# A change to a kernel

A Trainium2 kernel in Tile. Each change is traced through the code before it is run; then its result is given, and at the end why.

## The inputs

From the reference program:

~~~python
D_MODEL = 1024
BATCH = 1
SEQ = 256
DEPTH = 2
PLE_DIM = 256
N_EVEN = (DEPTH + 1) // 2
N_ODD = DEPTH // 2
DA_HEADS = 4
DA_HEAD_DIM = 64
DA_V_DIM = 2 * DA_HEAD_DIM
DA_QK_WIDTH = DA_HEADS * 2 * DA_HEAD_DIM
DA_WIDTH = DA_HEADS * DA_V_DIM
ROPE_THETA = 500000.0
ROT_DIM = DA_HEAD_DIM // 4
Q_BLOCK = 128
SC_WIDTH = 512
SC_WIDTH_CONV = 3
EVEN_IN_WIDTH = 3 * DA_QK_WIDTH // 2 * 2 // 2 * 0 + DA_QK_WIDTH * 2 + DA_WIDTH + 3 * SC_WIDTH
GM_WIDTH = D_MODEL
GM_GROUPS = 8
GM_GROUP_CH = GM_WIDTH // GM_GROUPS
GM_CHUNK = 128
D_FF = 2816
N_EXPERTS = 8
TOP_K = 2
MOE_BLOCK = 256
RMS_EPS = 1e-6
LN_EPS = 1e-5
kernel_name = "hybrid_diffattn_shortconv_gmlp_moe_ple"
_drawn_inputs = setup_inputs
def setup_inputs(seed: int = 0) -> dict:
    key = jax.random.key(seed)
    ks = list(jax.random.split(key, 40))
    cnt = [0]
    def nk():
        cnt[0] += 1
        return ks[cnt[0] - 1]
    def nrm(shape, scale):
        return scale * jax.random.normal(nk(), shape, jnp.float32)
    def gain(shape):
        return 1.0 + nrm(shape, 0.05)
    x = nrm((BATCH, SEQ, D_MODEL), 1.0)
    p = nrm((DEPTH, BATCH, SEQ, PLE_DIM), 1.0)
    positions = (jax.random.randint(nk(), (BATCH, 1), 0, 1024, jnp.int32)
                 + jnp.arange(SEQ, dtype=jnp.int32)[None, :])
    dsc = D_MODEL ** -0.5
    return {
        "x": x,
        "p": p,
        "positions": positions,
        "ln_mix": gain((DEPTH, D_MODEL)),
        "ln_ffn": gain((DEPTH, D_MODEL)),
        "ln_ple": gain((DEPTH, D_MODEL)),
        "a_w_in": nrm((N_EVEN, D_MODEL, EVEN_IN_WIDTH), dsc),
        "a_lambda": nrm((N_EVEN, 4, DA_HEAD_DIM), 0.1),
        "a_subln": gain((N_EVEN, DA_V_DIM)),
        "a_conv_w": nrm((N_EVEN, SC_WIDTH, SC_WIDTH_CONV), SC_WIDTH_CONV ** -0.5),
        "a_w_out": nrm((N_EVEN, DA_WIDTH + SC_WIDTH, D_MODEL), (DA_WIDTH + SC_WIDTH) ** -0.5),
        "ffn_w1": nrm((N_EVEN, D_MODEL, D_FF), dsc),
        "ffn_w3": nrm((N_EVEN, D_MODEL, D_FF), dsc),
        "ffn_w2": nrm((N_EVEN, D_FF, D_MODEL), D_FF ** -0.5),
        "c_w_in": nrm((N_ODD, D_MODEL, 2 * GM_WIDTH), dsc),
        "c_ln_g": gain((N_ODD, GM_WIDTH)),
        "c_ln_b": nrm((N_ODD, GM_WIDTH), 0.02),
        "c_w_s": nrm((N_ODD, GM_GROUPS, GM_CHUNK, GM_CHUNK), GM_CHUNK ** -0.5),
        "c_b_s": 1.0 + nrm((N_ODD, GM_GROUPS, GM_CHUNK), 0.1),
        "c_w_out": nrm((N_ODD, GM_WIDTH, D_MODEL), GM_WIDTH ** -0.5),
        "router_w": nrm((N_ODD, D_MODEL, N_EXPERTS), dsc),
        "moe_w1": nrm((N_ODD, N_EXPERTS, D_MODEL, D_FF), dsc),
        "moe_w3": nrm((N_ODD, N_EXPERTS, D_MODEL, D_FF), dsc),
        "moe_w2": nrm((N_ODD, N_EXPERTS, D_FF, D_MODEL), D_FF ** -0.5),
        "ple_gate": nrm((DEPTH, D_MODEL, D_MODEL), dsc),
        "ple_proj": nrm((DEPTH, PLE_DIM, D_MODEL), PLE_DIM ** -0.5),
        "final_norm": gain((D_MODEL,)),
    }
def setup_inputs(seed=0):
    import zlib
    import numpy as np
    out = dict(_drawn_inputs(seed))
    spreads = {}
    factors = {'ln_ple': 3.459, 'c_ln_b': 4.948, 'c_ln_g': 3.056}
    for name, (base, spread) in spreads.items():
        noise = np.random.default_rng([zlib.crc32(name.encode()), seed]).standard_normal(out[name].shape)
        drawn = base * np.exp(spread * noise) if base else spread * noise
        out[name] = jnp.asarray(drawn.astype(out[name].dtype))
    for name, factor in factors.items():
        out[name] = (out[name] * factor).astype(out[name].dtype)
    return out
~~~

## The kernel

This version passes the check below. Parts that the changes do not touch are left out, as marked.

~~~python
import math
from contextlib import ExitStack
import numpy as np
import concourse.bass as bass
import concourse.tile as tile
from concourse import mybir
from concourse._compat import with_exitstack
F32 = mybir.dt.float32
F32R = mybir.dt.float32r
BF = mybir.dt.bfloat16
I32 = mybir.dt.int32
U32 = mybir.dt.uint32
ET = mybir.EngineType
AF = mybir.ActivationFunctionType
ALU = mybir.AluOpType
AX = mybir.AxisListType
PSUM = bass.MemoryType.PSUM
P = 128
D = 1024
F = 2816
NE = 8
CAP = 128
SLICES = [384] * 6 + [256] * 2
SOFF = [sum(SLICES[:i]) for i in range(len(SLICES))]
NSL = len(SLICES)
RAWC = 3072
CVC = 1536
RAWA, RAWB = 4, 3
CVA, CVB = 4, 1
PARTS = [[(0, 512), (512, 512)], [(1024, 512), (1536, 512)], [(2048, 384), (2432, 384)]]
NPT = len(PARTS)
def first_of(s):
    return PARTS[s][0][0]
def wide(s):
    return sum(w for _, w in PARTS[s])
class Stream:
    def __init__(self, nc, raws, cvs, cols=RAWC, fixed=None):
        self.nc, self.raws, self.cvs, self.cols, self.fixed = nc, raws, cvs, cols, fixed
        self.specs, self.loaded, self.n_load = [], [], 0
        self.chunks, self.ready, self.n_conv = [], [], 0
        self.cur, self.pos, self.n_use = None, 0, 0
        self.spare = {}
        self.base, self.ahead, self.parts, self.stop = 0, len(cvs), 1, None
    def add(self, parts, lens):
        i = len(self.specs)
        self.specs.append(parts)
        off = 0
        for n in lens:
            self.chunks.append((i, off, n))
            off += n
    def rows(self, units, cut=0):
        total = sum(u[3] for u in units)
        room = total % self.cols or self.cols
        i = 0
        while i < len(units):
            j, n = i, 0
            while j < len(units) and n < room:
                n += units[j][3]
                j += 1
            assert n == room
            parts, off, a = [], 0, i
            while a < j:
                b = a + 1
                while b < j and units[b][0] is units[a][0] and units[b][2:] == units[a][2:] \
                        and units[b][1] == units[b - 1][1] + 1:
                    b += 1
                w, k, c0, n1 = units[a]
                src = w[k * P:(k + b - a) * P, c0:c0 + n1].rearrange("(k p) f -> p k f", p=P)
                parts.append((off, n1, b - a, src))
                off += n1 * (b - a)
                a = b
            m, q, u = -(-room // CVC), room // 512, 512
            if cut and j == len(units):
                m = cut
            if room % 512:
                q, u = room // 384, 384
            self.add(parts, [(q // m + (x < q % m)) * u for x in range(m)])
            i, room = j, self.cols
    def slab(self, w, s):
        n = SLICES[s]
        kk = min(8, self.cols // n)
        for k in range(0, 8, kk):
            src = w[k * P:(k + kk) * P, SOFF[s]:SOFF[s] + n].rearrange("(k p) f -> p k f", p=P)
            self.add([(0, n, kk, src)], [4 * n, 4 * n] if kk == 8 else [kk * n])
    def prefetch(self, most=99):
        depth = len(self.fixed[0]) if self.fixed else sum(n for _, n in self.raws)
        while self.n_load < len(self.specs):
            if self.n_load in self.spare:
                self.loaded.append((self.n_load, self.spare[self.n_load]))
                self.n_load += 1
                continue
            if sum(i not in self.spare for i, _ in self.loaded) >= min(depth, most):
                return
            if self.fixed:
                t = self.fixed[0][self.n_load % depth]
            else:
                q = (self.n_load - self.base - sum(self.base <= i < self.n_load for i in self.spare)) % depth
                pool = self.raws[0][0] if q < self.raws[0][1] else self.raws[1][0]
                t = pool.tile([P, RAWC], F32, tag="raw", name="raw")
            for off, w, m, src in self.specs[self.n_load]:
                self.nc.sync.dma_start(t[:, off:off + w * m].rearrange("p (k f) -> p k f", k=m), src)
            self.loaded.append((self.n_load, [(0, t)]))
            self.n_load += 1
    def set_aside(self, ti, tiles):
        (off, w, m, src), = self.specs[ti]
        assert off == 0 and m == len(tiles)
        for i, t in enumerate(tiles):
            self.nc.sync.dma_start(t, src[:, i])
        self.spare[ti] = [(i * w, t) for i, t in enumerate(tiles)]
    def convert(self):
        while self.n_conv < min(self.stop or len(self.chunks), self.n_use + self.ahead):
# ... lines 112 to 114 left out
            base, raw = [u for u in raw if u[0] <= off][-1]
            if self.fixed:
                hi, lo = self.fixed[1]
            else:
                cp = self.cvs[self.n_conv % len(self.cvs)]
                hi = cp.tile([P, CVC], F32R, tag="whi", name="whi")
                lo = cp.tile([P, CVC], F32R, tag="wlo", name="wlo")
            m = self.parts if n % (256 * self.parts) == 0 else 1
            for i in range(m):
                a, b = n * i // m, n * (i + 1) // m
# ... lines 125 to 127 left out
            self.n_conv += 1
            if self.n_conv == len(self.chunks) or self.chunks[self.n_conv][0] != ti:
                self.loaded.pop(0)
                self.prefetch()
    def take(self, n):
        if self.cur is None or self.pos == self.cur[2]:
            self.convert()
            self.cur, self.pos = self.ready.pop(0), 0
            self.n_use += 1
        hi, lo, m = self.cur
        o = self.pos
        self.pos += n
        assert self.pos <= m
        return hi[:, o:o + n], lo[:, o:o + n]
@with_exitstack
def decoder_trunk(ctx: ExitStack, tc: tile.TileContext, x, p, positions, ln_mix, ln_ffn, ln_ple, a_w_in,
                  a_lambda, a_subln, a_conv_w, a_w_out, ffn_w1, ffn_w3, ffn_w2, c_w_in, c_ln_g, c_ln_b,
                  c_w_s, c_b_s, c_w_out, router_w, moe_w1, moe_w3, moe_w2, ple_gate, ple_proj, final_norm,
                  out, stop=None):
    nc = tc.nc
    V, S, T, G = nc.vector, nc.scalar, nc.tensor, nc.gpsimd
    cst = ctx.enter_context(tc.tile_pool(name="cst", bufs=1))
    smp = ctx.enter_context(tc.tile_pool(name="smp", bufs=4))
    ohp = ctx.enter_context(tc.tile_pool(name="ohp", bufs=2))
    sop = ctx.enter_context(tc.tile_pool(name="sop", bufs=1))
    psp = ctx.enter_context(tc.tile_pool(name="psp", bufs=4, space=PSUM))
    rawp = ctx.enter_context(tc.tile_pool(name="rawp", bufs=RAWA))
    cvp = ctx.enter_context(tc.tile_pool(name="cvp", bufs=CVA))
    t4p = ctx.enter_context(tc.tile_pool(name="t4p", bufs=12))
    scope = ExitStack()
    ctx.enter_context(scope)
    cvp2 = scope.enter_context(tc.tile_pool(name="cvp2", bufs=CVB)) if CVB else None
    big = [scope.enter_context(tc.tile_pool(name="t4b", bufs=8))]
    fixed = {}
    def t4(shape=(P, 1024), dt=F32, name="t4"):
        if name in fixed:
            return fixed[name]
        return t4p.tile(list(shape), dt, tag="t4", name=name)
    def tb4(shape=(P, 1024), dt=F32, name="tb4"):
        if big[0] is None:
            return t4(shape, dt, name)
        return big[0].tile(list(shape), dt, tag="tb4", name=name)
    def bank(name="bank", g="B"):
        return psp.tile([P, 512], F32, tag="bank" + g, name=name)
    def sm(n=1, dt=F32, name="s"):
        return smp.tile([P, n], dt, tag=f"s{n}{dt}", name=name)
    def bcast(src, n, off=0):
        return bass.AP(tensor=src.tensor, offset=src.offset + off, ap=[[0, P], [1, n]])
    h = cst.tile([P, 2, D], F32, name="h")
    xs = x[0].rearrange("(t p) d -> p t d", p=P)
    def gain(src, i, eng=nc.gpsimd):
        t = t4(name="gain")
        eng.dma_start(t, bcast(src, D, i * D))
        return t
    g_row = t4(name="grow")
    nc.sync.dma_start(g_row[0:1], ln_mix[0:1])
    for sl in (slice(0, 512), slice(512, 1024)):
        nc.sync.dma_start(h[:, 0, sl], xs[:, 0, sl])
    st = Stream(nc, [(rawp, RAWA)], [cvp] * CVA + [cvp2] * CVB)
    wi = a_w_in[0]
    CQK, CV, CB, CC, CH = 0, 1024, 1536, 2048, 2560
    st.rows([(wi, 0, CQK, 1024)])
    st.rows([(wi, k, CQK, 1024) for k in range(1, 8)] + [(wi, k, c, 512) for c in (CV, CC, CH, CB) for k in range(8)])
    wo = a_w_out[0]
    st.rows([(wo, k, 0, 1024) for k in (4, 5, 6, 7, 0, 1, 2, 3)])
    pp0, pg0, ci, co = ple_proj[0], ple_gate[0], c_w_in[0], c_w_out[0]
    pp1, pg1 = ple_proj[1], ple_gate[1]
    st.rows([(pp0, k, 0, 1024) for k in range(2)])
    for s in range(NSL):
        st.slab(ffn_w1[0], s)
        st.slab(ffn_w3[0], s)
    w2f = ffn_w2[0]
    st.rows([(w2f, k, 0, 1024) for k in range(22)])
    st.rows([(pg0, k, 0, 1024) for k in range(8)])
    for c in (1024, 0):
        st.rows([(ci, k, c, 1024) for k in range(8)])
    st.rows([(co, k, 0, 1024) for k in range(8)])
    steps = [(e, s) for e in range(NE) for s in range(NPT)]
    m1 = [moe_w1[0, e] for e in range(NE)]
    m3 = [moe_w3[0, e] for e in range(NE)]
    m2 = [moe_w2[0, e] for e in range(NE)]
    beside = []
    def up_rows(e, s):
        return [(w, k, first_of(s), wide(s)) for w in (m1[e], m3[e]) for k in range(8)]
    def down_rows(e, s, n=D):
        return [(m2[e], first_of(s) // P + j, c, n) for c in range(0, D, n) for j in range(wide(s) // P)]
    def add_steps():
        st.rows(up_rows(0, 0))
        for e in range(NE):
            st.rows(up_rows(e, 1) + down_rows(e, 0), 0 if e else 3)
            if not e:
                beside.append(len(st.specs) - 1)
            st.rows(up_rows(e, 2))
            if e < NE - 1:
                st.rows(down_rows(e, 1) + up_rows(e + 1, 0))
                st.rows(down_rows(e, 2))
            else:
                st.rows(down_rows(e, 1))
                st.rows(down_rows(e, 2, 512))
    def add_again(stream, e):
        def one(w, k, c, n):
            stream.add([(0, n, 1, w[k * P:(k + 1) * P, c:c + n].rearrange("(k p) f -> p k f", p=P))], [n])
        for s in range(NPT + 1):
            if s < NPT:
                for w in (m1[e], m3[e]):
                    for k in range(8):
                        for c, n in PARTS[s]:
                            one(w, k, c, n)
            if s:
                for j in range(wide(s - 1) // P):
                    for c in (0, 512):
                        one(m2[e], first_of(s - 1) // P + j, c, 512)
    moe_tile, moe_chunk = len(st.specs), len(st.chunks)
    add_steps()
    st.parts = 2
    st.rows([(pp1, k, 0, 1024) for k in range(2)])
    st.rows([(pg1, k, 0, 1024) for k in range(8)])
    st.prefetch(1)
    nc.sync.dma_start(h[:, 1], xs[:, 1])
    st.prefetch(2)
    pos_i = cst.tile([P, 2], I32, name="pos_i")
    nc.sync.dma_start(pos_i, positions.rearrange("o (t p) -> p (o t)", p=P))
    lam_in = cst.tile([P, 256], F32, name="lam_in")
    nc.sync.dma_start(lam_in, bcast(a_lambda, 256))
    subl = cst.tile([P, 1], F32, name="subl")
    nc.sync.dma_start(subl, a_subln.rearrange("o p -> p o"))
    cw = cst.tile([P, 4, 3], F32, name="cw")
    nc.sync.dma_start(cw, a_conv_w[0].rearrange("(j p) w -> p j w", p=P))
    rw = cst.tile([P, 8, NE], F32, name="rw")
    nc.sync.dma_start(rw, router_w[0].rearrange("(k p) e -> p k e", p=P))
    st.prefetch()
    jp = t4((P, P), name="jp")
    G.iota(jp, pattern=[[1, P]], base=0, channel_multiplier=-1, allow_small_or_imprecise_dtypes=True)
    iota = cst.tile([P, P], F32, name="iota")
    G.iota(iota, pattern=[[1, P]], base=0, channel_multiplier=0, allow_small_or_imprecise_dtypes=True)
    ident = cst.tile([P, P], F32, name="ident")
    V.tensor_scalar(ident, jp, 0.0, None, op0=ALU.is_equal)
    before = cst.tile([P, P], BF, name="before")
    V.tensor_scalar(before, jp, 0.0, None, op0=ALU.is_gt)
    identb = cst.tile([P, P], BF, name="identb")
    V.tensor_scalar(identb, jp, 0.0, None, op0=ALU.is_equal)
    maskb = cst.tile([P, P], BF, name="maskb")
    V.tensor_scalar(maskb, jp, 0.0, -1e30, op0=ALU.is_gt, op1=ALU.mult)
    onesf = t4((1, P), name="onesf")
    V.memset(onesf, 1.0)
    rbc = cst.tile([P, 256], F32, name="rbc")
    ones = cst.tile([P, P], BF, name="ones")
    V.memset(ones, 1.0)
    mhalf = cst.tile([P, 4], F32, name="mhalf")
    V.memset(mhalf, -0.5)
    euler = cst.tile([P, 1], F32, name="euler")
    V.memset(euler, math.e)
    def rstd_of(ms, eps, m=1, more=()):
        v = sm(m, name="var")
        G.tensor_scalar(v, ms, eps, None, op0=ALU.add)
        for part in more:
            G.tensor_add(v, v, part)
        r = smp.tile([P, m], F32, tag=f"r{m}", name="rstd")
        G.tensor_tensor(r, v, mhalf[:, :m], op=ALU.pow)
        return r
    def halves():
        return [slice(0, 512), slice(512, 1024)]
    class Tr:
        def __init__(self, name, nb=8, small=0):
            nt = (nb + 3) // 4
            al = [tb4] * (nt - small) + [t4] * small
            self.h = [f((P, 4, 256), F32R, name + "h") for f in al]
            self.l = [f((P, 4, 256), F32R, name + "l") for f in al]
        def hi(self, k, tb=None):
            a = self.h[k // 4][:, k % 4]
            return a if tb is None else a[:, tb * P:(tb + 1) * P]
        def lo(self, k, tb=None):
            a = self.l[k // 4][:, k % 4]
            return a if tb is None else a[:, tb * P:(tb + 1) * P]
    hot = [False]
    def urgent(f):
        def run(*a, **k):
            if not hot[0]:
                return f(*a, **k)
            with tc.high_priority(150):
                return f(*a, **k)
        return run
    @urgent
    def mean_sq(tb, dst):
        ms = sm(2, name="ms")
        for i, sl in enumerate(halves()):
            S.activation(dst[:, sl], h[:, tb, sl], AF.Square, scale=D ** -0.5, accum_out=ms[:, i:i + 1])
        return rstd_of(ms[:, 0:1], 1e-6, 1, [ms[:, 1:2]])
    @urgent
    def gained(tb, g, dst):
        for i, sl in enumerate(halves()):
            V.tensor_mul(dst[:, sl], h[:, tb, sl], g[i] if isinstance(g, list) else g[:, sl])
    def rstds():
        junk = t4(name="sq")
        return [mean_sq(tb, junk) for tb in range(2)]
    def across(r):
        b = bank("rb")
        for tb in range(2):
            T.transpose(b[:, tb * P:(tb + 1) * P], r[tb].to_broadcast([P, P]), ident)
        S.activation(rbc, b[:, :256], AF.Copy)
    def on2(o, a, n=2):
        V.tensor_mul(o, a.rearrange("p (a c) -> p a c", c=256), rbc[:, None, :].to_broadcast([P, n, 256]))
    @urgent
    def transpose_split(tr, src, tb, nblk=8):
        for q in range(nblk // 4):
            b = bank("tp")
            for j in range(4):
                c = (q * 4 + j) * P
                T.transpose(b[:, j * P:(j + 1) * P], src[:, c:c + P], ident)
            bv = b.rearrange("p (a c) -> p a c", a=4)
            hi = tr.h[q][:, :, tb * P:(tb + 1) * P]
            S.activation(hi, bv, AF.Copy)
            V.tensor_sub(tr.l[q][:, :, tb * P:(tb + 1) * P], bv, hi.bitcast(F32))
    def norm_T(g, name, mid=None):
        tr, extra = Tr(name), None
        for tb in range(2):
            hg = t4(name="hg")
            gained(tb, g, hg)
            transpose_split(tr, hg, tb)
            if tb == 0 and mid:
                extra = mid()
        r = rstds()
        return (tr, r, extra) if mid else (tr, r)
    def mm3(o, ah, al, bh, bl, first, last, **kw):
        T.matmul(o, ah, bh, start=first, stop=False, **kw)
        T.matmul(o, ah, bl, start=False, stop=False, **kw)
        T.matmul(o, al, bh, start=False, stop=last, **kw)
    def lin_tok(tr, ks, banks, first=0, last=0, done=None, cuts=(((0, 512), (512, 512)),) * 2):
        todo = [(i, k, hf) for i, k in enumerate(ks) for hf in range(2)]
        n, npc = len(ks), 2 * len(ks)
        groups = ([todo[:first]] if first else []) + [[t] for t in todo[first:npc - last]] \
            + ([todo[npc - last:]] if last else [])
        for gi, grp in enumerate(groups):
            ws = [st.take(512) for _ in grp]
            end = gi == len(groups) - 1
            for tb in range(2):
                for ci, (c0, w) in enumerate(cuts[tb]):
                    o, b = slice(c0 % 512, c0 % 512 + w), banks[tb][ci][:, :w]
                    for (i, k, f), (wh, wl) in zip(grp, ws):
                        if f == c0 // 512:
                            mm3(b, tr.hi(k, tb), tr.lo(k, tb), wh[:, o], wl[:, o], i == 0, i == n - 1)
                    if end and done:
                        done(tb, slice(c0, c0 + w), b)
    def feat_piece(tr, k, wh, wl, nb, banks, col0, first, last):
        for j in range(nb):
            c = col0 + j * 256
            o = banks[c // 512][:, c % 512:c % 512 + 256]
            a, b = wh[:, j * P:(j + 1) * P], wl[:, j * P:(j + 1) * P]
            kw = dict(skip_group_check=True)
            T.matmul(o, a, tr.hi(k), start=first and c % 512 == 0, stop=False, **kw)
            T.matmul(o, a, tr.lo(k), start=False, stop=False, **kw)
            T.matmul(o, b, tr.hi(k), start=False, stop=last, **kw)
    def residual(r=None):
        @urgent
        def done(tb, sl, b):
            hs = h[:, tb, sl]
            if r is None:
                V.tensor_add(hs, b, hs)
            else:
                V.scalar_tensor_tensor(hs, b, r[tb], hs, op0=ALU.mult, op1=ALU.add)
        return done
    def load_p(i):
        pt = t4((P, 2, 256), name="pin")
        nc.gpsimd.dma_start(pt, p[i, 0].rearrange("(t p) d -> p t d", p=P))
        return pt
    def ple_t(pt):
        pT = t4((P, 2, 2, 256), F32R, "pT")
        b = bank("pT")
        for tb in range(2):
            for j in range(2):
                T.transpose(b[:, j * 256 + tb * P:j * 256 + (tb + 1) * P], pt[:, tb, j * P:(j + 1) * P], ident)
        bv = b.rearrange("p (a c) -> p a c", a=2)
        S.activation(pT[:, 0], bv, AF.Copy)
        V.tensor_sub(pT[:, 1], bv, pT[:, 0].bitcast(F32))
        return pT
    def ple_p(pT, grp="B"):
        pps = [t4(name="pps") for _ in range(2)]
        ws = [[st.take(512) for _ in range(2)] for _ in range(2)]
        for tb in range(2):
            ts = slice(tb * P, (tb + 1) * P)
            for hf in range(2):
                b = bank("pp", grp)
                for k in range(2):
                    mm3(b, pT[:, 0, k, ts], pT[:, 1, k, ts], *ws[k][hf], k == 0, k == 1)
                S.activation(pps[tb][:, hf * 512:(hf + 1) * 512], b, AF.Copy)
        return pps
    def finish():
        for tb in range(2):
            nc.sync.dma_start(out[0].rearrange("(t p) d -> p t d", p=P)[:, tb], h[:, tb])
    gb = [bank("gb") for _ in range(2)]
    for b, sl in zip(gb, halves()):
        T.matmul(b, onesf, g_row[0:1, sl], start=True, stop=True)
    hT, r_mix0 = norm_T(gb, "hT")
    across(r_mix0)
    r8 = cst.tile([P, 2], F32, name="r8")
# ... lines 423 to 434 left out
    posf = cst.tile([P, 2], F32, name="posf")
    V.tensor_copy(posf, pos_i)
    ang = cst.tile([P, 2, 8], F32, name="ang")
# ... lines 438 to 440 left out
    kk = cst.tile([P, 2, 8], F32, name="kk")
    MAGIC = 12582912.0
# ... lines 443 to 450 left out
    sin = cst.tile([P, 2, 8], F32, name="sin")
    cos = cst.tile([P, 2, 8], F32, name="cos")
# ... lines 453 to 456 left out
    lam = cst.tile([P, 1], F32, name="lam")
    ls = cst.tile([P, 2], F32, name="ls")
# ... lines 459 to 465 left out
    nlam = cst.tile([P, 1], F32, name="nlam")
# ... lines 467 to 493 left out
    sums = [cst.tile([P, 2, 4], F32, name=f"sums{i}") for i in range(2)]
    def attn_unit(qb, hd):
        n = (qb + 1) * P
        sc = [bank("sc") for _ in range(2)]
        for c in range(2):
            T.matmul(sc[c][:, qb * P:n], identb, maskb, start=True, stop=False, skip_group_check=True)
            T.matmul(sc[c][:, :n], qT[c * 64:(c + 1) * 64, hd, qb * P:(qb + 1) * P],
                     kT[c * 64:(c + 1) * 64, hd, :n], start=False, stop=True, skip_group_check=True)
        nm = sm(2, name="nm")
        su = sums[qb][:, :, hd:hd + 1]
        e = t4((P, 3, 256), name="e")
        for c in range(2):
            V.tensor_reduce(nm[:, c:c + 1], sc[c][:, :n], axis=AX.X, op=ALU.max, negate=True)
        for c in range(2):
            S.activation(e[:, c, :n], sc[c][:, :n], AF.Exp, bias=nm[:, c:c + 1], accum_out=su[:, c])
        lr = sm(2, name="lr")
        V.reciprocal(lr[:, 0:1], su[:, 1])
# ... lines 511 to 516 left out
    def attn_pv(qb):
        o = bank("pv")
        for hd in range(4):
            for kb in range(qb + 1):
                T.matmul(o[:, hd * P:(hd + 1) * P], wT[qb][:, hd, kb * P:(kb + 1) * P],
                         vv[:, kb, hd * P:(hd + 1) * P], start=hd == 0 and kb == 0, stop=kb == qb,
                         skip_group_check=True)
        r0 = sm(4, name="r0")
# ... lines 525 to 545 left out
    def attn():
        yield from attn_pre()
        for qb in range(2):
            for hd in range(4):
                attn_unit(qb, hd)
                yield
        for qb in range(2):
            attn_pv(qb)
            yield
    ag = attn()
    def hook():
        next(ag, None)
# ... lines 558 to 566 left out
    def feat512(evac):
        bks = [bank("fp", "A") for _ in range(2)]
        for k in range(8):
            wh, wl = st.take(512)
            feat_piece(hT, k, wh, wl, 4, bks, 0, k == 0, k == 7)
            if k % 2:
                hook()
        for i in range(2):
            evac(i, bks[i])
    def half(t, i):
        return t[:, 2 * i:2 * i + 2].rearrange("p a c -> p (a c)")
    cg = t4((P, 4, 256), name="cg")
    cv = t4((P, 4, 256), name="cv")
    def c_in(i, b):
        on2(cg[:, 2 * i:2 * i + 2], b)
    def conv_in(i, b):
        V.tensor_mul(half(cg, i), b, half(cg, i))
        on2(cg[:, 2 * i:2 * i + 2], half(cg, i))
        for j in (2 * i, 2 * i + 1):
            V.tensor_scalar(cv[:, j], cg[:, j], cw[:, j, 2:3], None, op0=ALU.mult)
            V.scalar_tensor_tensor(cv[:, j, 1:], cg[:, j, :255], cw[:, j, 1:2], cv[:, j, 1:],
                                   op0=ALU.mult, op1=ALU.add)
            V.scalar_tensor_tensor(cv[:, j, 2:], cg[:, j, :254], cw[:, j, 0:1], cv[:, j, 2:],
                                   op0=ALU.mult, op1=ALU.add)
        on2(cv[:, 2 * i:2 * i + 2], half(cv, i))
    def conv_out(i, b):
        V.tensor_mul(half(cv, i), b, half(cv, i))
        S.activation(half(cat.h[1], i), half(cv, i), AF.Copy)
        V.tensor_sub(half(cat.l[1], i), half(cv, i), half(cat.h[1], i).bitcast(F32))
# ... lines 596 to 598 left out
    for _ in ag:
# ... lines 600 to 606 left out
    def ple(g, pps, pT=None, gf=None):
        if pT is not None:
            hT, r, pps = norm_T(g, "hT", lambda: ple_p(pT))
        else:
            hT, r = norm_T(g, "hT")
        bk = [[bank("pg", "A") for _ in range(2)] for _ in range(2)]
        gts = [t4(name="gate") for _ in range(2)]
        parts, fs = [[], []], [None, None]
        @urgent
        def done(tb, sl, b):
            gt = gts[tb][:, sl]
            S.activation(gt, b, AF.Sigmoid, scale=r[tb])
            V.tensor_mul(gt, gt, pps[tb][:, sl])
            V.tensor_add(h[:, tb, sl], h[:, tb, sl], gt)
            if gf is None:
                return
            ms = sm(1, name="ms")
            S.activation(pps[tb][:, sl], h[:, tb, sl], AF.Square, scale=D ** -0.5, accum_out=ms)
            parts[tb].append(ms)
            (G if sl.stop - sl.start == 512 else V).tensor_mul(gt, h[:, tb, sl], gf[:, sl])
            if sl.stop < D:
                return
            fs[tb] = rstd_of(parts[tb][0], 1e-6, 1, parts[tb][1:])
            for hs in halves():
                o = gts[tb][:, hs]
                if tb:
                    V.tensor_scalar(o, o, fs[tb], None, op0=ALU.mult)
                else:
                    S.activation(o, o, AF.Copy, scale=fs[tb])
                nc.sync.dma_start(out[0].rearrange("(t p) d -> p t d", p=P)[:, tb, hs], o)
        cuts = [((0, 512), (512, 512))] * 2
        if gf is not None:
            cuts[1] = ((0, 512), (512, 256), (768, 256))
            bk[1].append(bank("pg"))
        lin_tok(hT, range(8), bk, 4, 6 if gf is None else 8, done, cuts)
    hT, r_ffn0, pps = norm_T(g_ffn0, "hT", lambda: ple_p(pT0))
    across(r_ffn0)
    gT = Tr("gT", 22, 4)
    for s in range(NSL):
        nb = SLICES[s] // P
        ab = [bank("ap", "A") for _ in range(2)]
        b3 = [bank("b3p") for _ in range(2)] if nb == 3 else [bank("b3p")]
        if nb == 2:
            ab = ab[:1]
        for bks in (ab, b3):
            for k in range(8):
                wh, wl = st.take(SLICES[s])
                feat_piece(hT, k, wh, wl, nb, bks, 0, k == 0, k == 7)
        gt = t4((P, 4, 256), name="sil")
        for i in range(len(ab)):
            n = min(2, nb - 2 * i)
            f0 = SOFF[s] // P + 2 * i
            sl = gt[:, 2 * i:2 * i + n].rearrange("p a c -> p (a c)")
            on2(gt[:, 2 * i:2 * i + n], ab[i][:, :n * 256], n)
            S.activation(sl, sl, AF.Silu)
            V.tensor_mul(sl, b3[i][:, :n * 256], sl)
            for j in range(n):
                S.activation(gT.hi(f0 + j), gt[:, 2 * i + j], AF.Copy)
                V.tensor_sub(gT.lo(f0 + j), gt[:, 2 * i + j], gT.hi(f0 + j).bitcast(F32))
    g_ple0 = gain(ln_ple, 0)
    bk = [[bank("f2", "A") for _ in range(2)] for _ in range(2)]
# ... lines 668 to 712 left out
    lin_tok(hT, range(8), bk, 4, 6, vdone)
    ub = [bank("up") for _ in range(4)]
    for k in range(8):
        for hf in range(2):
# ... lines 717 to 724 left out
    for i in range(4):
        b = bank("sgp")
        for j in range(2):
            gi = 2 * i + j
            for tb in range(2):
                T.matmul(b[:, j * 256 + tb * P:j * 256 + (tb + 1) * P], vn[tb][0][:, gi * P:(gi + 1) * P],
                         wsT[:, gi], start=j == 0 and tb == 0, stop=True, skip_group_check=True)
        tmp = t4((P, 2, 2, P), name="sgt")
        V.tensor_add(tmp, b.rearrange("p (a t c) -> p a t c", a=2, t=2),
# ... lines 734 to 740 left out
    st.stop = moe_chunk
# ... lines 742 to 747 left out
    rawp2 = ctx.enter_context(tc.tile_pool(name="rawp2", bufs=RAWB, reuse_waits="tile"))
    gp = ctx.enter_context(tc.tile_pool(name="gp", bufs=1, reuse_waits="tile"))
    st.raws, st.cvs, st.base, st.parts = [(rawp, RAWA), (rawp2, RAWB)], [cvp] * CVA, moe_tile, 1
    assert st.n_conv == moe_chunk
    st.prefetch()
    st.stop, st.ahead = None, CVA - 1
    st.convert()
    st.ahead = CVA
# ... lines 756 to 763 left out
    def square(tb, i):
        sl = halves()[i]
        S.activation(hT[tb].rearrange("p a c -> p (a c)")[:, sl], h[:, tb, sl], AF.Square, scale=D ** -0.5,
                     accum_out=sums[tb][:, i:i + 1])
# ... lines 768 to 782 left out
    def split_hi(tb, i):
        S.activation(hnh[tb][:, halves()[i]], hg[tb][:, halves()[i]], AF.Copy, scale=r_ffn1[tb])
    def split_hn(tb, i):
        sl, r = halves()[i], r_ffn1[tb]
        if tb == 0:
            split_hi(tb, i)
        V.scalar_tensor_tensor(hnl[tb][:, sl], hg[tb][:, sl], r, hnh[tb][:, sl].bitcast(F32), op0=ALU.mult,
                               op1=ALU.subtract)
# ... lines 791 to 806 left out
    m8 = cst.tile([P, 2, NE], F32, name="m8")
    i8 = cst.tile([P, 2, NE], U32, name="i8")
# ... lines 809 to 813 left out
    oh = cst.tile([P, 2, 2, NE], F32, name="oh")
    V.tensor_tensor(oh, iota[:, None, None, :NE].to_broadcast([P, 2, 2, NE]),
                    i2[:, :, :, None].to_broadcast([P, 2, 2, NE]), op=ALU.is_equal)
    A = cst.tile([P, 2, NE], BF, name="A")
    V.tensor_add(A, oh[:, :, 0], oh[:, :, 1])
    pen = cst.tile([P, 2, NE], F32, name="pen")
    V.tensor_scalar(pen, A, -1e4, 1e4, op0=ALU.mult, op1=ALU.add)
    b = bank("rk")
    T.matmul(b[:, 0:NE], before, A[:, 0], start=True, stop=True, skip_group_check=True)
    T.matmul(b[:, NE:2 * NE], before, A[:, 1], start=False, stop=False, skip_group_check=True)
    T.matmul(b[:, NE:2 * NE], ones, A[:, 0], start=False, stop=True, skip_group_check=True)
    T.matmul(b[:, 2 * NE:3 * NE], ones, A[:, 0], start=False, stop=False, skip_group_check=True)
    T.matmul(b[:, 2 * NE:3 * NE], ones, A[:, 1], start=False, stop=True, skip_group_check=True)
    rank = cst.tile([P, 2, NE], F32, name="rank")
    V.tensor_add(rank.rearrange("p t e -> p (t e)"), b[:, 0:2 * NE], pen.rearrange("p t e -> p (t e)"))
    cnt = cst.tile([P, NE + 1], F32, name="cnt")
    cnt_i = cst.tile([P, NE + 1], I32, name="cnt_i")
    rank2 = cst.tile([P, 2, NE], F32, name="rank2")
    Gt = cst.tile([P, 2, NE], F32, name="Gt")
    def counts():
        V.tensor_copy(cnt[:, :NE], b[:, 2 * NE:3 * NE])
        V.reduce_max(cnt[:, NE:NE + 1], cnt[:, :NE], axis=AX.X)
        V.tensor_copy(cnt_i, cnt)
        V.tensor_scalar(rank2, rank, -float(CAP), None, op0=ALU.add)
        g01 = sm(4, name="g01").rearrange("p (t j) -> p t j", t=2)
        for tb in range(2):
            df = sm(name="df")
            V.tensor_scalar(df, m8[:, tb, 1:2], m8[:, tb, 0:1], r_ffn1[tb], op0=ALU.subtract, op1=ALU.mult)
            G.tensor_tensor(g01[:, tb, 1:2], euler, df, op=ALU.pow)
        V.tensor_scalar(g01[:, :, 0:1], g01[:, :, 1:2], 1.0, None, op0=ALU.add)
        V.reciprocal(g01[:, :, 0:1], g01[:, :, 0:1])
        V.tensor_mul(g01[:, :, 1:2], g01[:, :, 1:2], g01[:, :, 0:1])
        V.tensor_mul(oh, oh, g01[:, :, :, None].to_broadcast([P, 2, 2, NE]))
        V.tensor_add(Gt, oh[:, :, 0], oh[:, :, 1])
    def prep(es, rk, ctxs):
        ne = len(es)
        so = fixed["so"] if "so" in fixed else sop.tile([P, 2, 2, P], F32R, tag="so", name="so")
        for tb in range(2):
            for i in range(2):
                V.tensor_scalar(so[:, tb, i], iota, rk[:, tb, es[i % ne]:es[i % ne] + 1], None, op0=ALU.is_equal)
        xg = [[t4((P, 8, P), F32R, f"xg{i}{a}") for a in range(2)] for i in range(ne)]
        for i in range(ne):
            ctxs[es[i]] = dict(x=[[xg[i][a][:, k] for k in range(8)] for a in range(2)], y=None)
        def gather(q, a):
            src, b = (hnh, hnl)[a], bank("xgp")
            for j in range(2):
                k = q * 2 + j
                for tb in range(2):
                    T.matmul(b[:, j * 256:(j + 1) * 256], src[tb][:, k * P:(k + 1) * P],
                             so[:, tb].rearrange("p a c -> p (a c)"), start=j == 0 and tb == 0,
                             stop=tb == 1, skip_group_check=True)
            bv = b.rearrange("p (j i c) -> p i j c", j=2, i=2)
            for i in range(ne):
                S.activation(xg[i][a][:, 2 * q:2 * q + 2], bv[:, i], AF.Copy)
        def gates(i):
            b = bank("gp")
            for tb in range(2):
                T.transpose(b[:, tb * P:(tb + 1) * P], so[:, tb, i].bitcast(F32), ident)
            for tb in range(2):
                T.matmul(b[:, 256:257], so[:, tb, i].bitcast(F32), Gt[:, tb, es[i]:es[i] + 1], start=False,
                         stop=tb == 1, skip_group_check=True)
            gs = fixed["gs"] if "gs" in fixed else ohp.tile([P, 256], F32R, tag="gs", name="gs")
            S.activation(gs, b[:, :256], AF.Copy)
            gg = fixed["gg"] if "gg" in fixed else ohp.tile([P, 1], F32, tag="gg", name="gg")
            V.tensor_copy(gg, b[:, 256:257])
            ctxs[es[i]].update(gs=gs, gg=gg)
        qa = [(q, a) for a in range(2) for q in range(4)] if rk is rank and es[0] == 0 else \
            [(q, a) for q in range(4) for a in range(2)]
        return [lambda q=q, a=a: gather(q, a) for q, a in qa], [lambda i=i: gates(i) for i in range(ne)]
    def mtile(name, shape, dt):
        return fixed[name] if name in fixed else gp.tile(shape, dt, tag=name, name=name)
    def up(c, s, stream):
        r = []
        for nm in ("a", "b"):
            o = [bank(nm, "A") for _ in PARTS[s]]
            for k in range(8):
                for (_, w), ob in zip(PARTS[s], o):
                    wh, wl = stream.take(w)
                    mm3(ob[:, :w], c["x"][0][k], c["x"][1][k], wh, wl, k == 0, k == 7)
            r.append(o)
        g = t4(name="g")
        for (c0, w), oa in zip(PARTS[s], r[0]):
            sl = slice(c0 - first_of(s), c0 - first_of(s) + w)
            S.activation(g[:, sl], oa[:, :w], AF.Silu)
        for (c0, w), ob in zip(PARTS[s], r[1]):
            sl = slice(c0 - first_of(s), c0 - first_of(s) + w)
            V.tensor_mul(g[:, sl], ob[:, :w], g[:, sl])
        return g
    def turn(g, s):
        t = mtile("gTe", [P, 2, 1024], F32R)
        for (c0, w) in PARTS[s]:
            c0 -= first_of(s)
            b = bank("gTp")
            for j in range(w // P):
                T.transpose(b[:, j * P:(j + 1) * P], g[:, c0 + j * P:c0 + (j + 1) * P], ident)
            S.activation(t[:, 0, c0:c0 + w], b[:, :w], AF.Copy)
            V.tensor_sub(t[:, 1, c0:c0 + w], b[:, :w], t[:, 0, c0:c0 + w].bitcast(F32))
        return t
    def down(c, s, t, stream, jobs=(), done=None):
        if c["y"] is None:
            c["y"] = [bank("y") for _ in range(2)]
        nb, jobs = wide(s) // P, list(jobs)
        todo = [(j, hf) for hf in range(2) for j in range(nb)] if done else [(j, hf) for j in range(nb) for hf in range(2)]
        for j, hf in todo:
            wh, wl = stream.take(512)
            mm3(c["y"][hf], t[:, 0, j * P:(j + 1) * P], t[:, 1, j * P:(j + 1) * P], wh, wl,
                s == 0 and j == 0, s == NPT - 1 and j == nb - 1)
            if done and j == nb - 1:
                done(hf)
            if jobs and hf:
                jobs.pop(0)()
        for f in jobs:
            f()
    def yevac(c, hf):
        t = c["yt", hf] = t4((P, 2, 512), F32R, "y")
        S.activation(t[:, 0], c["y"][hf], AF.Copy, scale=c["gg"])
        V.scalar_tensor_tensor(t[:, 1], c["y"][hf], c["gg"], t[:, 0].bitcast(F32), op0=ALU.mult, op1=ALU.subtract)
    def combine(c, hf):
        t, sl = c["yt", hf], halves()[hf]
        bs = [bank("cb") for _ in range(2)]
        for tb, b in enumerate(bs):
            for i in range(2):
                T.matmul(b, c["gs"][:, tb * P:(tb + 1) * P], t[:, i], start=i == 0, stop=i == 1)
        for tb, b in enumerate(bs):
            V.tensor_add(h[:, tb, sl], b, h[:, tb, sl])
    def first(steps, rk):
        e0, last = steps[0][0], steps[-1][0]
        ctxs = {}
        gather, gates = prep(list(range(e0, min(e0 + 1, last) + 1)), rk, ctxs)
        if rk is rank:
            split_hn(1, 0)
            split_hn(1, 1)
            counts()
            st.convert()
            order.__exit__(None, None, None)
        for f in gather:
            f()
        for f in gates:
            f()
        return ctxs
    def experts(steps, rk, stream, ctxs, jobs):
        e0, last = steps[0][0], steps[-1][0]
        prev, done = None, None
        for e, s in steps:
            end = (e, s) == steps[-1]
            g = up(ctxs[e], s, stream)
            if done is not None:
                for hf in range(2):
                    combine(done, hf)
                done = None
            work = jobs.pop((e, s), [])
            if s == NPT - 1 and e != last and (e - e0) % 2:
                gather, gates = prep((e + 1, e + 2)[:last - e], rk, ctxs)
                work = gather + work
                for i, f in enumerate(gates):
                    jobs.setdefault((e + 1 + i, 1), []).append(f)
            if prev is not None:
                pe, ps, pt = prev
                down(ctxs[pe], ps, pt, stream, work)
                if ps == NPT - 1:
                    done = ctxs.pop(pe)
                    for hf in range(2):
                        yevac(done, hf)
            t = (urgent(turn) if end and not stream.fixed else turn)(g, s)
            prev = (e, s, t)
        pe, ps, pt = prev
        if stream.fixed:
            down(ctxs[pe], ps, pt, stream)
            for hf in range(2):
                yevac(ctxs[pe], hf)
                combine(ctxs[pe], hf)
            return
        down(ctxs[pe], ps, pt, stream, (), urgent(lambda hf: yevac(ctxs[pe], hf)))
        for hf in range(2):
            urgent(combine)(ctxs[pe], hf)
    ctxs = first(steps, rank)
    st.set_aside(beside[0], [t4(name="spare") for _ in range(3)])
    tail = {}
    def tail_loads():
        tail["p"] = load_p(1)
        tail["g"] = gain(ln_ple, 1)
    def tail_gf():
        tail["gf"] = gain(final_norm, 0)
    def tail_p():
        tail["pT"] = ple_t(tail["p"])
    experts(steps, rank, st, ctxs, {(NE - 1, 0): [tail_loads], (NE - 1, 1): [tail_p, tail_gf]})
    if stop == "moe":
        return finish()
    ple(tail["g"], None, tail["pT"], tail["gf"])
_INS = ['x', 'p', 'positions', 'ln_mix', 'ln_ffn', 'ln_ple', 'a_w_in', 'a_lambda', 'a_subln', 'a_conv_w',
        'a_w_out', 'ffn_w1', 'ffn_w3', 'ffn_w2', 'c_w_in', 'c_ln_g', 'c_ln_b', 'c_w_s', 'c_b_s', 'c_w_out',
        'router_w', 'moe_w1', 'moe_w3', 'moe_w2', 'ple_gate', 'ple_proj', 'final_norm']
_OUTS = [((1, 256, 1024), 'float32')]
def kernel(**inputs):
    import concourse.bacc as _bacc
    from concourse.bass_utils import run_bass_kernel_spmd as _run
    nc = _bacc.Bacc("TRN2", target_bir_lowering=False, num_devices=1)
    arrays, args = {}, []
    for name in _INS:
        a = np.ascontiguousarray(inputs[name])
        arrays[f"in_{name}_dram"] = a
        args.append(nc.dram_tensor(f"in_{name}_dram", a.shape, mybir.dt.from_np(a.dtype),
                                   kind="ExternalInput").ap())
    for i, (shape, dtype) in enumerate(_OUTS):
        args.append(nc.dram_tensor(f"out_{i}_dram", shape, mybir.dt.from_np(np.dtype(dtype)),
                                   kind="ExternalOutput").ap())
    with tile.TileContext(nc) as tc:
        decoder_trunk(tc, *args)
    r = _run(nc, [arrays], core_ids=[0])
    return r.results[0]["out_0_dram"]
~~~

## The check

Each version is built for the chip and then run in the instruction-level simulator with its race detector on. The run must end, and the outputs must be finite and agree with the reference within bounds. A version can fail by a data race, a semaphore race, a deadlock, NaN or inf, wrong values, a read of memory that it has not written, or a refusal by the build. The simulator fills memory that was never written with NaN and refuses most reads of bytes that still belong to an earlier tile. Tile gives a tile its slot at its first write; tiles of one tag take their slots in the order in which the code first writes them, while other ready work may be reordered; a deadlock over slots is found when the kernel is built. The race detector takes semaphore waits and drains, with what follows from them, as order. Queue order serves between TensorE's matmuls and transposes, except in the row-tile case below; on another engine it does not order a compute instruction's write after an earlier compute instruction's read, whatever the distance. It also counts as data races, when nothing orders them, two engines on one PSUM bank and 32-partition quadrant, reads included; two matmuls from different row tiles of one tiling mode into one bank and quadrant; and two Pool instructions in which different Q7 cores both read or both write the same 16 partitions, the cores being counted from each operand's start partition. A wait on an engine's compute instruction covers its earlier compute instructions. Most reads of SBUF or PSUM bytes last written under another tensor's name are refused, padding included.

## Change 1, to the kernel above

~~~diff
--- before.py
+++ after.py
@@ -27,12 +27,12 @@
 CVC = 1536
 RAWA, RAWB = 4, 3
 CVA, CVB = 4, 1
-PARTS = [[(0, 512), (512, 512)], [(1024, 512), (1536, 512)], [(2048, 384), (2432, 384)]]
-NPT = len(PARTS)
-def first_of(s):
-    return PARTS[s][0][0]
-def wide(s):
-    return sum(w for _, w in PARTS[s])
+MAIN = [[(0, 512), (512, 512)], [(1024, 512), (1536, 512)], [(2048, 384), (2432, 384)]]
+AGAIN = [[u] for u in zip(SOFF, SLICES)]
+def first_of(parts):
+    return parts[0][0]
+def wide(parts):
+    return sum(w for _, w in parts)
 class Stream:
     def __init__(self, nc, raws, cvs, cols=RAWC, fixed=None):
         self.nc, self.raws, self.cvs, self.cols, self.fixed = nc, raws, cvs, cols, fixed
@@ -202,15 +202,16 @@
     for c in (1024, 0):
         st.rows([(ci, k, c, 1024) for k in range(8)])
     st.rows([(co, k, 0, 1024) for k in range(8)])
-    steps = [(e, s) for e in range(NE) for s in range(NPT)]
+    steps = [(e, s) for e in range(NE) for s in MAIN]
     m1 = [moe_w1[0, e] for e in range(NE)]
     m3 = [moe_w3[0, e] for e in range(NE)]
     m2 = [moe_w2[0, e] for e in range(NE)]
     beside = []
     def up_rows(e, s):
-        return [(w, k, first_of(s), wide(s)) for w in (m1[e], m3[e]) for k in range(8)]
+        return [(w, k, first_of(MAIN[s]), wide(MAIN[s])) for w in (m1[e], m3[e]) for k in range(8)]
     def down_rows(e, s, n=D):
-        return [(m2[e], first_of(s) // P + j, c, n) for c in range(0, D, n) for j in range(wide(s) // P)]
+        f0, nb = first_of(MAIN[s]) // P, wide(MAIN[s]) // P
+        return [(m2[e], f0 + j, c, n) for c in range(0, D, n) for j in range(nb)]
     def add_steps():
         st.rows(up_rows(0, 0))
         for e in range(NE):
@@ -227,16 +228,15 @@
     def add_again(stream, e):
         def one(w, k, c, n):
             stream.add([(0, n, 1, w[k * P:(k + 1) * P, c:c + n].rearrange("(k p) f -> p k f", p=P))], [n])
-        for s in range(NPT + 1):
-            if s < NPT:
-                for w in (m1[e], m3[e]):
-                    for k in range(8):
-                        for c, n in PARTS[s]:
-                            one(w, k, c, n)
-            if s:
-                for j in range(wide(s - 1) // P):
+        for up, down in zip(AGAIN + [[]], [[]] + AGAIN):
+            for w in (m1[e], m3[e]):
+                for k in range(8):
+                    for c, n in up:
+                        one(w, k, c, n)
+            for c0, n in down:
+                for j in range(n // P):
                     for c in (0, 512):
-                        one(m2[e], first_of(s - 1) // P + j, c, 512)
+                        one(m2[e], c0 // P + j, c, 512)
     moe_tile, moe_chunk = len(st.specs), len(st.chunks)
     add_steps()
     st.parts = 2
@@ -885,23 +885,23 @@
     def up(c, s, stream):
         r = []
         for nm in ("a", "b"):
-            o = [bank(nm, "A") for _ in PARTS[s]]
+            o = [bank(nm, "A") for _ in s]
             for k in range(8):
-                for (_, w), ob in zip(PARTS[s], o):
+                for (_, w), ob in zip(s, o):
                     wh, wl = stream.take(w)
                     mm3(ob[:, :w], c["x"][0][k], c["x"][1][k], wh, wl, k == 0, k == 7)
             r.append(o)
         g = t4(name="g")
-        for (c0, w), oa in zip(PARTS[s], r[0]):
+        for (c0, w), oa in zip(s, r[0]):
             sl = slice(c0 - first_of(s), c0 - first_of(s) + w)
             S.activation(g[:, sl], oa[:, :w], AF.Silu)
-        for (c0, w), ob in zip(PARTS[s], r[1]):
+        for (c0, w), ob in zip(s, r[1]):
             sl = slice(c0 - first_of(s), c0 - first_of(s) + w)
             V.tensor_mul(g[:, sl], ob[:, :w], g[:, sl])
         return g
     def turn(g, s):
         t = mtile("gTe", [P, 2, 1024], F32R)
-        for (c0, w) in PARTS[s]:
+        for (c0, w) in s:
             c0 -= first_of(s)
             b = bank("gTp")
             for j in range(w // P):
@@ -917,7 +917,7 @@
         for j, hf in todo:
             wh, wl = stream.take(512)
             mm3(c["y"][hf], t[:, 0, j * P:(j + 1) * P], t[:, 1, j * P:(j + 1) * P], wh, wl,
-                s == 0 and j == 0, s == NPT - 1 and j == nb - 1)
+                first_of(s) == 0 and j == 0, first_of(s) + wide(s) == F and j == nb - 1)
             if done and j == nb - 1:
                 done(hf)
             if jobs and hf:
@@ -961,8 +961,9 @@
                 for hf in range(2):
                     combine(done, hf)
                 done = None
-            work = jobs.pop((e, s), [])
-            if s == NPT - 1 and e != last and (e - e0) % 2:
+            at = (e, [u for x, u in steps if x == e].index(s))
+            work = jobs.pop(at, [])
+            if s is steps[-1][1] and e != last and (e - e0) % 2:
                 gather, gates = prep((e + 1, e + 2)[:last - e], rk, ctxs)
                 work = gather + work
                 for i, f in enumerate(gates):
@@ -970,7 +971,7 @@
             if prev is not None:
                 pe, ps, pt = prev
                 down(ctxs[pe], ps, pt, stream, work)
-                if ps == NPT - 1:
+                if ps is steps[-1][1]:
                     done = ctxs.pop(pe)
                     for hf in range(2):
                         yevac(done, hf)
@@ -988,7 +989,12 @@
             urgent(combine)(ctxs[pe], hf)
     ctxs = first(steps, rank)
     st.set_aside(beside[0], [t4(name="spare") for _ in range(3)])
-    tail = {}
+    tail, again = {}, {}
+    def again_tiles():
+        gr = t4((P, 2, 512), name="gr")
+        again.update({f"xg0{a}": t4((P, 8, P), F32R) for a in range(2)})
+        again.update(g=gr[:, 0], raw2=gr[:, 1], cvo=t4((P, 2, 512), F32R, "cvo"),
+                     so=sop.tile([P, 2, 2, P], F32R, tag="so", name="so2"))
     def tail_loads():
         tail["p"] = load_p(1)
         tail["g"] = gain(ln_ple, 1)
@@ -996,7 +1002,23 @@
         tail["gf"] = gain(final_norm, 0)
     def tail_p():
         tail["pT"] = ple_t(tail["p"])
-    experts(steps, rank, st, ctxs, {(NE - 1, 0): [tail_loads], (NE - 1, 1): [tail_p, tail_gf]})
+    experts(steps, rank, st, ctxs, {(NE - 1, 2): [again_tiles, tail_loads, tail_p, tail_gf]})
+    cmax = nc.values_load(cnt_i[0:1, NE:NE + 1], min_val=0, max_val=256)
+    fixed.update(again)
+    gy = mtile("gTe", [P, 2, 1024], F32R)
+    fixed.update(gTe=gy[:, :, :384], y=gy[:, :, 512:], gs=ohp.tile([P, 256], F32R, tag="gs", name="gs2"),
+                 gg=ohp.tile([P, 1], F32, tag="gg", name="gg2"))
+    raws, cvf = [again["raw2"]], (again["cvo"][:, 0], again["cvo"][:, 1])
+    with tc.If(cmax > CAP):
+        for e in range(NE):
+            ce = nc.values_load(cnt_i[0:1, e:e + 1], min_val=0, max_val=256)
+            with tc.If(ce > CAP):
+                st2 = Stream(nc, [], [None], 512, (raws, cvf))
+                es = [(e, s) for s in AGAIN]
+                add_again(st2, e)
+                st2.prefetch()
+                experts(es, rank2, st2, first(es, rank2), {})
+    fixed.clear()
     if stop == "moe":
         return finish()
     ple(tail["g"], None, tail["pT"], tail["gf"])
~~~

### Trace

1. The hunks in order.
- `PARTS` becomes `MAIN`, and `AGAIN` is built from `SOFF`/`SLICES`. `first_of` and `wide` now take a list of parts.
- `steps` carries part lists. `up_rows` and `down_rows` index `MAIN[s]`.
- `add_again` walks `AGAIN` with a one-slice lag.
- `up`, `turn` and `down` take part lists. Start/stop flags are computed from columns.
- `experts` looks jobs up by position and compares slices with `is`.
- `again_tiles` creates t4 tiles `gr`, two xg, `cvo`, and an `so` tile. All tail jobs move to `(NE - 1, 2)`.
- After the main experts come `values_load`, the `fixed` fills, a new `gTe` tile, gs2/gg2, nested `tc.If`s, and `fixed.clear()`.

2. Names. `SLICES` and `SOFF` are defined just above `AGAIN`. `zip` gives (0,384), (384,384) … (1920,384), (2304,256), (2560,256); the last ends at 2816 = F. No printed line still uses `NPT` or `PARTS`. `up_rows(0, 0)` still passes an integer and indexes `MAIN`. `down_rows(0,1)` gives f0 = 8, nb = 8, as before; slice 2 gives f0 = 16, nb = 6.

3. Does the main path keep its flags? `first_of(s) == 0 and j == 0` is true only for (0,512). `first_of(s) + wide(s) == F`: 0+1024, 1024+1024 and 2048+768 = 2816, so only the third. These equal the old tests.

4. Does `s is steps[-1][1]` hold? `steps` stores the `MAIN` list objects themselves, so `MAIN[2]` is identical for every e. `.index(s)` compares by value and the slices differ, so `at` is (e,0), (e,1), (e,2). Gate jobs set at `(e + 1 + i, 1)` are found. For e = 1, prep(2,3) runs; for e = 5, prep(6,7); for e = 7, `e != last` is false and no prep runs.

5. Tail jobs at (7,2). `prev` is (7, MAIN[1]), nb = 8, so jobs pop at hf = 1 for j = 0..3: `again_tiles`, `tail_loads`, `tail_p`, `tail_gf`. `tail["p"]` exists before `tail_p`. `ple_t` uses one bankB while y holds two: three of four, and the `cb` banks of expert 6 came earlier. `pT` is fully written before its later reads. The transposes wait on the pin DMA, which costs time only.

6. t4 slots, 12. Where hnh/hnl live is in lines left out; suppose the worst, four t4 tiles, now held to the If because `gather` reads them there. At (7,2): 4 + xg of expert 7 (2) + g (1) + pin, gain, pT, gf (4) = 11. Then two y tiles: xg7 is finished after up(7,2), pin after pT, so 4+3+1+2 = 10. In the If: 4 + gain, pT, gf (3) + gr, xg00, xg01, cvo (4) = 11, with y released by `combine`. The four again tiles get slots only at first write, inside the If, not at the `t4()` call. During experts 6 and 7 the hnh hold resembles that of experts 2 to 5: 4 + xg 4 + y 2 + g 1 = 11, and the next g waits on a y that `combine` frees without needing that g's slot. No cycle shows.

7. After the If, does `ple` find room? hnh/hnl and the again tiles have no later reader. It keeps g, pT, gf (3), and takes hT 4, hg, sq, pps 2, gates 2, as before. `fixed.clear()` comes first, so no name is captured by a stale tile.

8. bufs=1 pools. `mtile("gTe", …)` is called after `fixed.update(again)`, but `again` has no key `gTe`, so it makes a real new tile. Its first write, in the If, waits for the previous gTe, whose last reader is down(7,2), before the If. `so2` likewise follows the so of prep(6,7), last read by that expert pair's gates. gs2 and gg2 have bufs 2; experts 6 and 7 are finished. gTe uses columns 0:384 and y columns 512:1024 of the 1024: disjoint.

9. `fixed` names against lookups. `prep` asks for `xg00`, `xg01` (ne = 1): keys `xg0{a}` match. `up` asks for `g`: `gr[:, 0]`, 512 wide against 384 used. `yevac` asks for `y`: [P,2,512] F32R. `so`, `gs`, `gg` are present. With ne = 1, `es[i % ne]` duplicates the one-hot in both halves, so all of `so` is written before the matmul reads its 256 columns; only `bv[:, 0]` is evacuated. `gates` reads `so[:, tb, 0]`. Each xg is written over k = 0..7 in full.

10. The second stream's order. `zip(AGAIN + [[]], [[]] + AGAIN)`: trip 0 adds 16 up units of 384 and no down; trip 1 adds up of slice 1 then 3·2 down units of slice 0; trip 8 adds no up and 2·2 down units of slice 7. `experts` takes up 0; up 1, down 0; …; up 7, down 6; and after the loop down 7. Within `down`, done is None, so the order is j then hf, as `for c in (0, 512)`. Every chunk size equals its take: 384, 256 or 512.

11. Single staging buffers. `cvs = [None]` gives `ahead` = 1. First take: n_conv 0 < 0+1 converts one, n_use becomes 1. Second take converts one more, after the three matmuls of the first were traced. So hi/lo are overwritten only after their readers, and Tile adds the wait. For raws depth is 1: `prefetch` loads one; after its conversion `loaded.pop(0)` then the next load into `gr[:, 1]`. Three lines of `convert` before and inside the loop are left out; the printed ones handle `fixed`. The spec view is k = 1, n ≤ 512, fitting the half-tile. A DMA never overlaps `gr[:, 0]`.

12. PSUM in the If. bankA: one a, one b per slice, of four. bankB: y 2, gTp 1; at the end y 2 + cb 2 = 4. The first y matmul per bank has start at slice 0, j = 0, and stop at slice 7, j = 1 (2560+256 = F). Hardly a leak: each half has its own bank.

13. Arithmetic. `rank2 = rank - 128`; tokens with rank ≥ 128 match iota 0..127, earlier ones are negative, and unselected ones stay near 1e4. Gates come from `Gt`. The result adds to h. `rank2`, `cnt_i` and `Gt` are written by `counts()` inside `first(steps, rank)`. `cnt_i` is int32, at most 256, and column NE holds the maximum, so the outer If covers each inner one. Before the change such tokens were lost, so the addition is right either way.

14. Does a skipped If leave unwritten reads? No later line reads gr, xg, cvo, gy, so2, gs2 or gg2. With it taken, each is rewritten before reading in every expert's block. Bytes of gTe read are those written: 384 or 256.

15. Legality and space. DMA writes SBUF; VectorE and ScalarE write the F32R tiles; no GpSimd operand touches PSUM, which the Trainium skill forbids. No pool gains a tag or slot. h is updated by VectorE under tracked dependencies.

16. Weighing. No fault survives. The riskiest new access is the If's first write into a full-looking t4 pool and the gTe slot; the count of 11 of 12 and the last gTe read in down(7,2) close it. Residual doubt is how tiles held across the nested Ifs are scheduled. A pass is forecast.

Verdict before the run: it passes the check (chance of passing: 77 in 100).

### Result

The version passed the check. It also gave the right result on a Trainium2 chip.

## Why change 1 passed

A near version deadlocked:

~~~text
DeadlockException: Deadlock detected!
Tile whi_18540 (needed by I-18542, InstActivation from kernel.py::125) is waiting for a slot of tag 'whi' (without tag= or offset=, a tile's tag is its name) of pool 'cvp' (bufs=4); all of that tag's slots are held by whi_10434, whi_10450, whi_10463, whi_18536.
Tile raw2_10329 (needed by I-10512, BassTileConditionalBlock from kernel.py::1009) is waiting for a slot of tag 't4' of pool 't4p' (bufs=12); only 7 of that tag's slots are held (by gain_10344, gain_10374, hnh_4112, hnh_4113, hnl_4114, hnl_4115, pT_10356), but this control-flow block can't start until as many are free as its body uses.
[cut]
~~~

From that version to this one (the hunks that bear on the fault; 8 others are left out):

~~~diff
--- before.py
+++ after.py
@@ -28,10 +28,10 @@
 RAWA, RAWB = 4, 3
 CVA, CVB = 4, 1
-PARTS = [[(0, 512), (512, 512)], [(1024, 512), (1536, 512)], [(2048, 384), (2432, 384)]]
-NPT = len(PARTS)
-def first_of(s):
-    return PARTS[s][0][0]
-def wide(s):
-    return sum(w for _, w in PARTS[s])
+MAIN = [[(0, 512), (512, 512)], [(1024, 512), (1536, 512)], [(2048, 384), (2432, 384)]]
+AGAIN = [[u] for u in zip(SOFF, SLICES)]
+def first_of(parts):
+    return parts[0][0]
+def wide(parts):
+    return sum(w for _, w in parts)
 class Stream:
     def __init__(self, nc, raws, cvs, cols=RAWC, fixed=None):
@@ -991,7 +992,8 @@
     tail, again = {}, {}
     def again_tiles():
+        gr = t4((P, 2, 512), name="gr")
         again.update({f"xg0{a}": t4((P, 8, P), F32R) for a in range(2)})
-        again.update(y=t4((P, 2, 512), F32R, "y2"), cvo=t4((P, 2, 512), F32R, "cvo"), raw2=t4((P, 512), name="raw2"),
-                     g=t4(name="g2"), so=sop.tile([P, 2, 2, P], F32R, tag="so", name="so2"))
+        again.update(g=gr[:, 0], raw2=gr[:, 1], cvo=t4((P, 2, 512), F32R, "cvo"),
+                     so=sop.tile([P, 2, 2, P], F32R, tag="so", name="so2"))
     def tail_loads():
         tail["p"] = load_p(1)
@@ -1003,7 +1005,8 @@
     experts(steps, rank, st, ctxs, {(NE - 1, 2): [again_tiles, tail_loads, tail_p, tail_gf]})
     cmax = nc.values_load(cnt_i[0:1, NE:NE + 1], min_val=0, max_val=256)
-    again.update(gTe=mtile("gTe", [P, 2, 1024], F32R), gs=ohp.tile([P, 256], F32R, tag="gs", name="gs2"),
+    fixed.update(again)
+    gy = mtile("gTe", [P, 2, 1024], F32R)
+    fixed.update(gTe=gy[:, :, :384], y=gy[:, :, 512:], gs=ohp.tile([P, 256], F32R, tag="gs", name="gs2"),
                  gg=ohp.tile([P, 1], F32, tag="gg", name="gg2"))
-    fixed.update(again)
     raws, cvf = [again["raw2"]], (again["cvo"][:, 0], again["cvo"][:, 1])
     with tc.If(cmax > CAP):
@@ -1012,5 +1015,5 @@
             with tc.If(ce > CAP):
                 st2 = Stream(nc, [], [None], 512, (raws, cvf))
-                es = [(e, s) for s in range(NPT)]
+                es = [(e, s) for s in AGAIN]
                 add_again(st2, e)
                 st2.prefetch()
~~~

The tightest place is tag `t4`, 12 slots. The rule, stated in the near version's message, is that a control-flow block "can't start until as many are free as its body uses".

That message lists seven slots held at the `tc.If`: two `hnh` and two `hnl`, which `gather` reads inside the block, and two `gain` and `pT`, which `ple` reads after it. None can be released before the block, so five are free.

The near version's body wanted six: two xg tiles, `y2`, `cvo`, `raw2` and `g2`. 7 + 6 = 13. The block could never start. The `whi` wait is likely downstream: converted chunks for `ple` wait for work behind the block.

This version needs four: `gr`, two xg, `cvo`. 7 + 4 = 11. `again.update(g=gr[:, 0], raw2=gr[:, 1], ...)` puts two uses in one slot, and `y=gy[:, :, 512:]` moves y into the `gTe` tile of pool `gp`. The slices make both fit: `AGAIN = [[u] for u in zip(SOFF, SLICES)]` is at most 384 wide, so g fits 512 columns and `gTe` fits `gy[:, :, :384]`, where main slices 1024 wide would not.

The trace in hindsight. The forecast was right. Step 6 decided it: 4 + 3 + 4 = 11 of 12 in the If, the seven held slots matching the message's list. It assumed that hnh and hnl are four `t4` tiles, their allocation being left out; the message confirms it. Step 6 had tiles take slots at first write inside the block; it did not know that the block needs all of them free before it starts, and 11 satisfies that too. Its remark that in experts 6 and 7 "the next g waits on a y" does not follow from its own count: 11 of 12 held leaves that g a slot, so it need not wait.

Step 11 is false: "Three lines of `convert` before and inside the loop are left out". Six are: 112 to 114 and 125 to 127.

The pass settles step 16's doubt over scheduling across the nested Ifs.

To carry over. When a runtime `tc.If` body first writes tiles of a shared tag, and uses in all no more tiles of that tag than `bufs`, add the slots for the tiles it first writes to those held across it (tiles already written that are read or written inside the block, or after it by work that cannot run before the block), and compare the sum with `bufs`; such a block needs all the slots for the tiles it first writes free before it starts.
